# A change to a kernel

A Trainium2 kernel in raw Bass. Each change is traced through the code before it is run; then its result is given, and at the end why.

## The inputs

From the reference program:

~~~python
D_MODEL = 1024
BATCH = 1
SEQ = 2048
DEPTH = 1
HEAD_DIM = 64
ATTN_WIDTH = D_MODEL // 2
N_HEADS = ATTN_WIDTH // HEAD_DIM
N_KV_HEADS = 2
KV_GROUP = N_HEADS // N_KV_HEADS
KV_WIDTH = N_KV_HEADS * HEAD_DIM
WINDOW = 128
ATTN_BLOCK = 128
ROPE_THETA = 10000.0
NEG_INF = -1e30
LRU_WIDTH = D_MODEL - ATTN_WIDTH
LRU_BLOCKS = 8
LRU_BLOCK_DIM = LRU_WIDTH // LRU_BLOCKS
CONV_WIDTH = 4
LRU_C = 8.0
MIX_WIDTH = ATTN_WIDTH + LRU_WIDTH
IN_WIDTH = ATTN_WIDTH + 2 * KV_WIDTH + 2 * LRU_WIDTH
N_EXPERTS = 64
TOP_K = 8
N_GROUPS = 8
TOPK_GROUPS = 4
D_EXPERT = D_MODEL // 4
ROUTED_SCALE = 2.5
MOE_BLOCK = 128
ALPHA = (2.0 * DEPTH) ** 0.25
BETA = (8.0 * DEPTH) ** -0.25
NORM_EPS = 1e-5
kernel_name = "hymba_swa_rglru_moe_deepnorm"
_drawn_inputs = setup_inputs
def setup_inputs(seed: int = 0) -> dict:
    key = jax.random.key(seed)
    ks = jax.random.split(key, 32)
    L = DEPTH
    f32 = jnp.float32
    def nrm(k, shape, scale):
        return jax.random.normal(k, shape, f32) * scale
    u = jax.random.uniform(ks[8], (L, LRU_WIDTH), f32, minval=0.9, maxval=0.999)
    s = u ** (1.0 / LRU_C)
    lam = jnp.log(s) - jnp.log1p(-s)
    return {
        "x": nrm(ks[0], (BATCH, SEQ, D_MODEL), 1.0),
        "w_in": nrm(ks[1], (L, D_MODEL, IN_WIDTH), D_MODEL ** -0.5),
        "conv_w": nrm(ks[2], (L, CONV_WIDTH, LRU_WIDTH), CONV_WIDTH ** -0.5),
        "conv_b": nrm(ks[3], (L, LRU_WIDTH), 0.02),
        "w_rg": nrm(ks[4], (L, LRU_BLOCKS, LRU_BLOCK_DIM, LRU_BLOCK_DIM), LRU_BLOCK_DIM ** -0.5),
        "b_rg": nrm(ks[5], (L, LRU_WIDTH), 0.02),
        "w_ig": nrm(ks[6], (L, LRU_BLOCKS, LRU_BLOCK_DIM, LRU_BLOCK_DIM), LRU_BLOCK_DIM ** -0.5),
        "b_ig": nrm(ks[7], (L, LRU_WIDTH), 0.02),
        "lam": lam,
        "sinks": nrm(ks[9], (L, N_HEADS), 0.5),
        "g_attn": 1.0 + nrm(ks[10], (L, ATTN_WIDTH), 0.02),
        "g_lru": 1.0 + nrm(ks[11], (L, LRU_WIDTH), 0.02),
        "w_out": nrm(ks[12], (L, MIX_WIDTH, D_MODEL), MIX_WIDTH ** -0.5 * BETA),
        "ln1_g": 1.0 + nrm(ks[13], (L, D_MODEL), 0.02),
        "ln1_b": nrm(ks[14], (L, D_MODEL), 0.02),
        "w_router": nrm(ks[15], (L, D_MODEL, N_EXPERTS), D_MODEL ** -0.5),
        "e_bias": nrm(ks[16], (L, N_EXPERTS), 0.01),
        "w_gate": nrm(ks[17], (L, N_EXPERTS, D_MODEL, D_EXPERT), D_MODEL ** -0.5),
        "w_up": nrm(ks[18], (L, N_EXPERTS, D_MODEL, D_EXPERT), D_MODEL ** -0.5),
        "w_down": nrm(ks[19], (L, N_EXPERTS, D_EXPERT, D_MODEL), D_EXPERT ** -0.5 * BETA),
        "ws_gate": nrm(ks[20], (L, D_MODEL, D_EXPERT), D_MODEL ** -0.5),
        "ws_up": nrm(ks[21], (L, D_MODEL, D_EXPERT), D_MODEL ** -0.5),
        "ws_down": nrm(ks[22], (L, D_EXPERT, D_MODEL), D_EXPERT ** -0.5 * BETA),
        "ln2_g": 1.0 + nrm(ks[23], (L, D_MODEL), 0.02),
        "ln2_b": nrm(ks[24], (L, D_MODEL), 0.02),
    }
def setup_inputs(seed=0):
    import zlib
    import numpy as np
    out = dict(_drawn_inputs(seed))
    spreads = {}
    factors = {'b_rg': 4.924, 'b_ig': 4.215, 'sinks': 4.88, 'ln2_g': 2.912, 'ln2_b': 2.849}
    for name, (base, spread) in spreads.items():
        noise = np.random.default_rng([zlib.crc32(name.encode()), seed]).standard_normal(out[name].shape)
        drawn = base * np.exp(spread * noise) if base else spread * noise
        out[name] = __import__('jax').numpy.asarray(drawn.astype(out[name].dtype))
    for name, factor in factors.items():
        out[name] = (out[name] * factor).astype(out[name].dtype)
    return out
~~~

## The kernel

This version passes the check below. Parts that the changes do not touch are left out, as marked.

~~~python
from contextlib import ExitStack
import numpy as np
import concourse.bass as bass
from concourse import mybir
P = 128
D = 1024
SEQ = 2048
TILES = SEQ // P
KC = D // P
HD = 64
HEADS = 8
KVH = 2
# ... lines 13 to 20 left out
GROUPS = TILES // GROUP
EXPERTS = 64
TOP_K = 8
# ... lines 24 to 26 left out
FE = 256
ROUTED_SCALE = 2.5
BLOCKS = SEQ * TOP_K // P + EXPERTS
ROW_W = D + EXPERTS
ROWS = SEQ + P
# ... lines 32 to 36 left out
AHEAD = 4
TURN = 4
WORDS = BLOCKS + AHEAD
NEXT_BIT, RANK_BIT, FIRST_BIT = 6, 12, 19
F = mybir.dt.float32
# ... lines 42 to 48 left out
    def __init__(self, sem, per_turn, lead=0):
        self.sem, self.per_turn, self.lead = sem, per_turn, lead
# ... lines 51 to 55 left out
    def __init__(self, ctx, nc, name, shape, uses, sem, lead=0):
# ... lines 57 to 65 left out
def numbered(names, banks):
    return {n: (banks[i % len(banks)], i // len(banks)) for i, n in enumerate(names)}
def bcast(ap, axis, n):
    pairs = [list(x) for x in ap.ap]
    pairs.insert(axis, [0, n])
    return bass.AP(tensor=ap.tensor, offset=ap.offset, ap=pairs)
def mixer(nc, passed, x, w_in, conv_w, conv_b, w_rg, b_rg, w_ig, b_ig, lam, sinks, g_attn, g_lru,
          ident_h, cos_h, sin_h, mask_h, maskf_h, mixed, ssa, ssl):
    spent = []
    with ExitStack() as ctx:
        def sb(name, shape, dt=F):
            return ctx.enter_context(nc.sbuf_tensor(name, shape, dt))
        def sem(name, per_turn=1):
            spent.append(nc.alloc_semaphore(name=name))
            return Marks(spent[-1], per_turn)
        win = sb("win", [P, KC, IN_W])
        xs = [sb(f"xs{i}", [P, D]) for i in range(GROUP)]
# ... lines 83 to 100 left out
        sp = sb("sp", [P, 8, LC])
        nsink = sb("nsink", [P, HEADS])
        first = sb("first", [P, GROUPS])
        tiny = sb("tiny", [P, 1])
        ones = sb("ones", [P, 1])
# ... lines 106 to 112 left out
        S = sb("S", [P, HEADS, P])
# ... lines 114 to 141 left out
        consts_in = sem("consts_in", 0)
# ... lines 143 to 146 left out
        zeroed = sem("zeroed", 0)
# ... lines 148 to 178 left out
        def _(sp_):
# ... lines 180 to 184 left out
            with nc.allow_non_contiguous_dma("small constants"):
                sp_.dma_start(cos[:], cos_h.rearrange("(n p) d -> p n d", p=P)).then_inc(consts_in.sem, 16)
                sp_.dma_start(sin[:], sin_h.rearrange("(n p) d -> p n d", p=P)).then_inc(consts_in.sem, 16)
                sp_.dma_start(low[:], mask_h).then_inc(consts_in.sem, 16)
                sp_.dma_start(keep[:], maskf_h).then_inc(consts_in.sem, 16)
                sp_.dma_start(cw[:], conv_w[0].rearrange("k (c p) -> p k c", p=P)).then_inc(consts_in.sem, 16)
                for dst, v in ((cb, conv_b), (brg, b_rg), (big, b_ig), (gat, g_attn), (glr, g_lru)):
                    sp_.dma_start(dst, v[0].rearrange("(c p) -> p c", p=P)).then_inc(consts_in.sem, 16)
                sp_.dma_start(nsink[:], bcast(sinks[0], 0, P)).then_inc(consts_in.sem, 16)
                sp_.wait_ge(zeroed.sem, 2)
                for w_, t_ in ((w_rg, wr), (w_ig, wi)):
                    wv = w_[0].rearrange("(c h) i j -> h i c j", h=2)
                    for h in range(2):
                        sp_.dma_start(t_[h * HD:(h + 1) * HD, :, h * HD:(h + 1) * HD], wv[h]).then_inc(consts_in.sem, 16)
            sp_.wait_ge(consts_in.sem, 16 * N_CONST + 32)
# ... lines 200 to 204 left out
            def load_x(t, g):
# ... lines 206 to 208 left out
                with sp_.If(g < GROUPS - 1):
                    row = nc.s_assert_within(((g + 2) & (GROUPS - 1)) * GT + t * P, 0, SEQ - P,
# ... lines 211 to 237 left out
        def _(pool):
            nc.gpsimd.memset(wr[:], 0.0).then_inc(zeroed.sem, 1)
            nc.gpsimd.memset(wi[:], 0.0).then_inc(zeroed.sem, 1)
            pool.wait_ge(zeroed.sem, 2)
# ... lines 242 to 245 left out
            nc.gpsimd.memset(tiny[:], 1e-30).then_inc(zeroed.sem, 1)
            nc.gpsimd.memset(ones[:], 1.0).then_inc(zeroed.sem, 1)
            nc.gpsimd.memset(first[:, 1:], 0.0).then_inc(zeroed.sem, 1)
            nc.gpsimd.memset(first[:, 0:1], NEG).then_inc(zeroed.sem, 1)
# ... lines 250 to 264 left out
        def _(act):
# ... lines 266 to 274 left out
            act.wait_ge(zeroed.sem, 6)
# ... lines 276 to 290 left out
            def prev_scores(t, g, halves=range(2)):
                for r in halves:
                    psS.full.wait(act, g, 2 * t + r + 1)
                    carry_wait(act, passed)
                    bias = first[:, bass.ds(g, 1)] if t == 0 else 0.0
# ... lines 296 to 319 left out
            with act.Fori(0, GROUPS) as g:
# ... lines 321 to 325 left out
                act.wait_ge(consts_in.sem, 16 * N_CONST + 32)
# ... lines 327 to 367 left out
        def _(dve):
            dve.wait_ge(consts_in.sem, 16 * N_CONST + 32)
# ... lines 370 to 378 left out
            def rope_part(part, t, g):
                name, lo, nh = (("q", 0, HEADS), ("kv", HEADS, KVH))[part]
# ... lines 381 to 387 left out
                r0 = R0[:, lo:lo + nh, :].rearrange("p h (s d) -> p h s d", s=2)
                r1 = R1[:, lo:lo + nh, :].rearrange("p h (s d) -> p h s d", s=2)
# ... lines 390 to 413 left out
            def current(t, g, r):
                prev_s.wait(dve, g, 2 * t + r + 1)
                carry_wait(dve, passed)
                nc.vector.copy_predicated(heads_of[r], bcast(bcast(low[:], 1, 2), 1, KVH),
                                          psS.tile[:, :, :, P:2 * P]).then_inc(psS.done.sem, 1)
            def scores_max(t, g):
# ... lines 420 to 426 left out
                nc.vector.tensor_tensor(ds, nm, nsink[:], ALU.subtract).then_inc(ds_s.sem, 1)
# ... lines 428 to 432 left out
            def evac_p(t, g):
                b, u = T[f"p{t}"]
                b.wait_full(dve, g, u)
                nc.vector.tensor_tensor(PTc[:], b.tile[:], bcast(keep[:, 0, :], 1, HEADS), ALU.mult)
                nc.vector.tensor_tensor(PTp[:], b.tile[:], bcast(keep[:, 1, :], 1, HEADS), ALU.mult).then_inc(b.done.sem, 1)
            def evac_o(t, g):
# ... lines 439 to 442 left out
                nc.vector.tensor_tensor(O[:].rearrange("p (h d) -> p h d", h=HEADS),
                                        b.tile[:].rearrange("p (h d) -> p h d", h=HEADS),
                                        bcast(rden, 2, HD), ALU.mult).then_inc(b.done.sem, 1)
            def evac_ot(t, g):
# ... lines 447 to 452 left out
                nc.vector.tensor_tensor(MT[t % 2][:], b.tile[:, 0:4, :], bcast(gat, 2, P), ALU.mult).then_inc(b.done.sem, 1)
            with dve.Fori(0, GROUPS) as g:
# ... lines 455 to 517 left out
                nc.vector.tensor_tensor(XC[:], XC[:], bcast(glr, 2, GT), ALU.mult).then_inc(lrT_s.sem, 1)
# ... lines 519 to 523 left out
        def _(pe):
# ... lines 525 to 607 left out
            with pe.Fori(0, GROUPS) as g:
# ... lines 609 to 616 left out
                pe.wait_ge(consts_in.sem, 16 * N_CONST + 32)
# ... lines 618 to 632 left out
                for t in range(1, GROUP):
                    for n, ks in enumerate((early, late)):
# ... lines 635 to 659 left out
                for t in range(GROUP):
                    for c in (0, LC - 1):
                        m = nc.tensor.matmul(b.tile[:, t:t + 1], A2[:, c, t * P:(t + 1) * P], ones[:, 0:1],
# ... lines 663 to 671 left out
    def wait(self, eng, sem, behind=0, per=1, of=None):
# ... lines 673 to 708 left out
def output_and_route(nc, passed, x, w_out, ln1_g, ln1_b, w_router, e_bias, ident_h, before_h, mixed, ssa, ssl,
                     htab, hT_d, mask, cum, raw_gu, prefetch, row_out, hT_out, spent):
    with ExitStack() as ctx:
        def sb(name, shape, dt=F):
            return ctx.enter_context(nc.sbuf_tensor(name, shape, dt))
        def ps(name, shape):
            return ctx.enter_context(nc.psum_tensor(name, shape, F))
        def sem(name):
            return ctx.enter_context(nc.semaphore(name))
        wo = raw_gu[:].rearrange("p s k n -> p (s k n)").rearrange("p (k n) -> p k n", n=D)
        wo_hi = sb("wo_hi", [P, KC, D], FR)
        wo_lo = sb("wo_lo", [P, KC, D], FR)
        wr = sb("wrouter", [P, KC, EXPERTS])
        ident = sb("ident2", [P, P])
        before = sb("before", [P, EGROUPS, EGROUPS])
        gain = sb("gain1", [P, D])
        bias = sb("bias1", [P, D])
# ... lines 726 to 730 left out
        xt = [sb(f"xt{i}", [P, D]) for i in range(2)]
        mT_hi = [sb(f"mT_hi{i}", [P, KC, P], FR) for i in range(2)]
        mT_lo = [sb(f"mT_lo{i}", [P, KC, P], FR) for i in range(2)]
        xa = sb("xa", [P, D])
        z = sb("z", [P, D])
        zn = sb("zn", [P, D])
        row = [sb(f"row{i}", [P, ROW_W]) for i in range(2)]
# ... lines 738 to 762 left out
        consts_in = sem("consts2_in")
# ... lines 764 to 791 left out
        def _(sp):
# ... lines 793 to 802 left out
            def stores(s):
                s.wait(sp, w_s)
                carry_wait(sp, passed)
                sp.dma_start(htab[bass.ds(s.n * P, P), :], row[s.slot][:]).then_inc(row_out[s.slot], 16)
                s.wait(sp, hT_s)
                carry_wait(sp, passed)
                sp.dma_start(hT_d[bass.ds(s.n, 1)].rearrange("a p k t -> p (a k) t"),
                             hT[s.slot][:]).then_inc(hT_out[s.slot], 16)
# ... lines 811 to 821 left out
        def _(pool):
            nc.gpsimd.memset(eps[:], EPS).then_inc(consts_set, 1)
            nc.gpsimd.memset(nhalf[:], -0.5).then_inc(consts_set, 1)
            nc.gpsimd.memset(cum[:, 0, :], 0.0).then_inc(consts_set, 1)
# ... lines 826 to 833 left out
            def low(s):
                s.wait(pool, mhi_s)
                carry_wait(pool, passed)
                nc.gpsimd.tensor_tensor(mT_lo[s.slot][:], mT[s.slot][:], mT_hi[s.slot][:], ALU.subtract).then_inc(mlo_s, 1)
            two_deep(pool, TILES, low, rsqrt)
        @block.scalar
        def _(act):
            with nc.allow_non_contiguous_dma("small constants"):
                act.dma_start(wr[:], w_router[0].rearrange("(k p) n -> p k n", p=P)).then_inc(consts_in, 16)
                act.dma_start(ident[:], ident_h).then_inc(consts_in, 16)
                act.dma_start(before[:], bcast(before_h, 0, P)).then_inc(consts_in, 16)
                act.dma_start(gain[:], bcast(ln1_g[0], 0, P)).then_inc(consts_in, 16)
                act.dma_start(bias[:], bcast(ln1_b[0], 0, P)).then_inc(consts_in, 16)
                act.dma_start(ebias[:], bcast(e_bias[0], 0, P)).then_inc(consts_in, 16)
# ... lines 848 to 850 left out
            def high(s):
                s.wait_slot(act, mixed_in, per=16)
                if not isinstance(s.n, int) or s.n >= 2:
                    act.wait_ge(proj_s, (s.n - 1) * 2)
                nc.scalar.activation(mT_hi[s.slot][:], mT[s.slot][:], ACT.Copy).then_inc(mhi_s, 1)
            for c in range(KC):
                act.wait_ge(wo_in[c // 2], 16)
                nc.scalar.activation(wo_hi[:, c, :], wo[:, c, :], ACT.Copy).then_inc(wohi_s, 1)
                if c == 0:
                    high(Step(0, 0))
            def head(s):
                if not (isinstance(s.n, int) and s.n == TILES - 1):
                    high(s.next())
# ... lines 864 to 869 left out
            def turned(s):
                s.wait(act, hTps_s)
                act.wait_ge(hT_out[s.slot], 16 * s.turn)
# ... lines 873 to 879 left out
        def _(dve):
# ... lines 881 to 883 left out
            for c in range(KC):
                dve.wait_ge(wohi_s, c + 1)
                nc.vector.tensor_tensor(wo_lo[:, c, :], wo[:, c, :], wo_hi[:, c, :], ALU.subtract).then_inc(wolo_s, 1)
            dve.wait_ge(consts_in, 16 * 6)
# ... lines 888 to 910 left out
            def gain_bias(s):
                s.wait(dve, zn_s)
                dve.wait_ge(row_out[s.slot], 16 * s.turn)
                nc.vector.tensor_tensor(row[s.slot][:, 0:D], zn[:], gain[:], ALU.mult).then_inc(zg_s, 1)
                s.wait(dve, zg_s)
                nc.vector.tensor_tensor(row[s.slot][:, 0:D], row[s.slot][:, 0:D], bias[:], ALU.add).then_inc(h_s, 1)
            def chain(s, done):
                def link(ins):
                    nonlocal done
                    done += 1
                    ins.then_inc(topk_s, 1)
                    dve.wait_ge(topk_s, s.n * TOPK_STEPS + done)
                    return done
# ... lines 924 to 932 left out
            def group_order(s):
                link = chain(s, 2)
                link(nc.vector.tensor_tensor(gs[:], g8[:, :, 0], g8[:, :, 1], ALU.add))
                gj = bcast(gs[:], 1, EGROUPS)
                gi = bcast(gs[:], 2, EGROUPS)
# ... lines 938 to 941 left out
            def choose(s):
# ... lines 943 to 946 left out
                link(nc.vector.tensor_tensor(msel[:].rearrange("p (g e) -> p g e", g=EGROUPS),
                                             sel[:].rearrange("p (g e) -> p g e", g=EGROUPS),
                                             bcast(gm[:], 2, EG_SIZE), ALU.mult))
                link(nc.vector.tensor_tensor(msel[:].rearrange("p (g e) -> p g e", g=EGROUPS),
                                             msel[:].rearrange("p (g e) -> p g e", g=EGROUPS),
                                             bcast(gneg[:], 2, EG_SIZE), ALU.add))
# ... lines 953 to 958 left out
                nc.vector.tensor_tensor(cum[:, bass.ds(s.n + 1, 1), :].rearrange("p a e -> p (a e)"),
                                        cum[:, bass.ds(s.n, 1), :].rearrange("p a e -> p (a e)"), m, ALU.add).then_inc(wt_s, 1)
# ... lines 961 to 966 left out
                nc.vector.tensor_scalar(row[s.slot][:, D:ROW_W], wts[:], wrec[:], ROUTED_SCALE,
# ... lines 968 to 970 left out
        def _(pe):
# ... lines 972 to 980 left out
            def half(s, acc, k0, h):
                for n, (left, right) in enumerate(((mT_hi, wo_hi), (mT_hi, wo_lo), (mT_lo, wo_hi))):
                    if n == 2 and k0 == 0 and h == 0:
                        s.wait(pe, mlo_s)
                    for k in range(4):
                        m = nc.tensor.matmul(acc[:, h, :], left[s.slot][:, k0 + k, :], right[:, k0 + k, h * 512:(h + 1) * 512],
# ... lines 987 to 990 left out
            def turn(s):
                pe.wait_ge(consts_in, 16 * 6)
# ... lines 993 to 1004 left out
def place_and_share(nc, ident_h, tri_h, token_h, blockno_h, iota_h, pad_h, mask, cum, dpf, dbf, tv, table, n_turns, idx,
                    shared_in, raw_gu, raw_d, htab, hT_d, acc, prefetch_first, prefetch_second, row_out, hT_out):
    with ExitStack() as ctx:
        def sb(name, shape, dt=F):
            return ctx.enter_context(nc.sbuf_tensor(name, shape, dt))
        def ps(name, shape):
            return ctx.enter_context(nc.psum_tensor(name, shape, F))
        def sem(name):
            return ctx.enter_context(nc.semaphore(name))
        BF = mybir.dt.bfloat16
        s_gu = sb("s_gu", [P, 2, KC, 2 * FE], FR)
        s_d = sb("s_d", [P, 2, FE // P, D], FR)
        tri = sb("tri", [P, P], BF)
        ones = sb("ones3", [P, P], BF)
        maskb = sb("maskb", [P, TILES, EXPERTS], BF)
        cumb = sb("cumb", [P, TILES + 1, EXPERTS], BF)
        trif = sb("trif", [P, P])
        ident = sb("ident3", [P, P])
        token = sb("token", [P, TILES])
        blockno = sb("blockno", [P, 2])
        iota = sb("iota", [P, BLOCKS])
        pad = sb("pad", [P, 1])
# ... lines 1027 to 1029 left out
        one = sb("one", [P, EXPERTS])
# ... lines 1031 to 1046 left out
        hT_lo = [sb(f"hT_lo{i}", [P, KC, P], FR) for i in range(2)]
        h = [sb(f"h4_{i}", [P, D]) for i in range(2)]
        sg = sb("sg", [P, FE])
        H = [sb(f"H4_{i}", [P, FE]) for i in range(2)]
        HT_hi = sb("HT4_hi", [P, FE // P, P], FR)
        HT_lo = sb("HT4_lo", [P, FE // P, P], FR)
        out = [sb(f"out4_{i}", [P, D]) for i in range(2)]
        OP = [sb(f"OP{i}", [P, TOP_K, P], FR) for i in range(2)]
# ... lines 1055 to 1061 stand in the diff
        psG = [ps(f"psG{i}", [P, 2 * FE]) for i in range(2)]
        psH = ps("psH", [P, 512])
        psY = ps("psY", [P, 2, 512])
        consts_in = sem("consts3_in")
        late_in = sem("late3_in")
        seq = sem("place_seq")
# ... lines 1068 to 1073 stand in the diff
        row_s = sem("row_s")
        shared_hi_s = sem("shared_hi_s")
        shared_lo_s = sem("shared_lo_s")
        pads_out = sem("pads_out")
        hThi_s = sem("hThi4_s")
        hTlo_s = sem("hTlo4_s")
        hT_in = [sem(f"hT4_in{i}") for i in range(2)]
# ... lines 1081 to 1092 left out
        idx_s = sem("idx_s")
        gu_pieces = [(raw_gu[:, 1, 2 * c:2 * c + 2, :], s_gu[:, 0, 2 * c:2 * c + 2, :], s_gu[:, 1, 2 * c:2 * c + 2, :]) for c in range(KC // 2)]
        d_pieces = [(raw_d[:, 1, c, :], s_d[:, 0, c, :], s_d[:, 1, c, :]) for c in range(FE // P)]
        PIECES = len(gu_pieces) + len(d_pieces)
        block = ctx.enter_context(nc.Block())
        @block.sync
        def _(sp):
            def load_hT(n):
                sp.wait_ge(hT_out[n % 2], 16 * (n // 2 + 1))
                if n >= 2:
                    sp.wait_ge(hTlo_s, n - 1)
                sp.dma_start(hT[n % 2][:], hT_d[n]).then_inc(hT_in[n % 2], 16)
            def load_h(n):
                sp.wait_ge(row_out[n % 2], 16 * (n // 2 + 1))
                if n >= 2:
                    sp.wait_ge(out_s, n - 1)
                sp.dma_start(h[n % 2][:], htab[n * P:(n + 1) * P, 0:D]).then_inc(h_in[n % 2], 16)
            def store(n):
                sp.wait_ge(out_s, n + 1)
# ... lines 1112 to 1126 stand in the diff
            sp.wait_ge(shared_hi_s, PIECES)
            sp.wait_ge(shared_lo_s, PIECES)
            prefetch_second(sp)
            for n in range(TILES):
                store(n)
                if n + 2 < TILES:
                    load_h(n + 2)
                if n + 4 < TILES:
# ... lines 1135 to 1152 stand in the diff
                if n >= 2:
                    act.wait_ge(gu_s, n - 1)
                nc.scalar.activation(hT_hi[n % 2][:], hT[n % 2][:], ACT.Copy).then_inc(hThi_s, 1)
            def silu(n):
                act.wait_ge(gu_s, n + 1)
                if n:
                    act.wait_ge(H_s, n)
                nc.scalar.activation(sg[:], psG[n % 2][:, 0:FE], ACT.Silu).then_inc(silu_s, 1)
            def high_HT(n):
                act.wait_ge(HTps_s, n + 1)
# ... lines 1163 to 1172 stand in the diff
            silu(0)
            for n in range(TILES):
                if n + 2 < TILES:
                    high(n + 2)
                if n + 1 < TILES:
                    silu(n + 1)
                high_HT(n)
        @block.vector
        def _(dve):
            done = [0]
            def link(ins):
                done[0] += 1
                ins.then_inc(seq, 1)
                dve.wait_ge(seq, done[0])
            def low(n):
                dve.wait_ge(hThi_s, n + 1)
                nc.vector.tensor_tensor(hT_lo[n % 2][:], hT[n % 2][:], hT_hi[n % 2][:], ALU.subtract).then_inc(hTlo_s, 1)
# ... lines 1190 to 1194 left out
            def low_HT(n):
                dve.wait_ge(HThi_s, n + 1)
                nc.vector.tensor_tensor(HT_lo[:], psH[:, 0:FE].rearrange("p (a b) -> p a b", a=2), HT_hi[:],
                                        ALU.subtract).then_inc(HTlo_s, 1)
            def one_hot(n):
                if n >= 2:
                    dve.wait_ge(disp_s, n - 1)
                for k in range(TOP_K):
                    nc.vector.tensor_scalar(OP[n % 2][:, k, :], iota[:, 0:P], dpf[:, n, k:k + 1], None, ALU.is_equal)
                    last = nc.vector.tensor_scalar(OB[n % 2][:, k, :], iota[:], dbf[:, n, k:k + 1], tv[:, n, k:k + 1],
                                                   ALU.is_equal, ALU.mult)
                last.then_inc(hot_s, 1)
            def finish(n):
                dve.wait_ge(y_s, n + 1)
# ... lines 1209 to 1214 stand in the diff
            def expert_starts():
                dve.wait_ge(count_s, 1)
                link(nc.vector.tensor_scalar(nbi[:], psC[:, 0:EXPERTS], float(P - 1), None, ALU.add))
                link(nc.vector.tensor_scalar(nbj[:], nbi[:], 7, None, ALU.arith_shift_right))
                link(nc.vector.tensor_copy(nb[:], nbj[:]))
                link(nc.vector.tensor_tensor_scan(out=bend[:], data0=one[:], data1=nb[:], initial=0.0, op0=ALU.mult, op1=ALU.add))
                link(nc.vector.tensor_tensor(bs[:], bend[:], nb[:], ALU.subtract))
                link(nc.vector.tensor_scalar(bst[:], bs[:], float(P), 1.0, ALU.mult, ALU.add))
            def positions():
                dve.wait_ge(count_s, 3)
                nc.vector.tensor_tensor(dm, psRank[:], bcast(bst[:], 1, TILES), ALU.add).then_inc(dm_s, 1)
                dve.wait_ge(dm_s, 1)
                link(nc.vector.tensor_tensor(dm, dm, mask[:], ALU.mult))
                for n in range(TILES):
                    last = nc.vector.max(d8[:, n, :], dm[:, n, :])
                link(last)
                link(nc.vector.tensor_scalar(di[:], d8[:], -1.0, None, ALU.add))
                link(nc.vector.tensor_scalar(dj[:], di[:], P - 1, None, ALU.bitwise_and))
# ... lines 1233 to 1245 stand in the diff
                link(nc.vector.tensor_reduce(be[:, 0, j:j + 1], cmp[:], AX.X, ALU.add))
                link(nc.vector.tensor_scalar(cmp[:], bs[:], bclamp[:, j:j + 1], None, ALU.is_le))
                link(nc.vector.tensor_tensor(cmp[:], cmp[:], used[:], ALU.mult))
                link(nc.vector.tensor_reduce(be[:, 1, j:j + 1], cmp[:], AX.X, ALU.add))
                link(nc.vector.tensor_scalar(cmp[:], rank[:], be[:, 1, j:j + 1], None, ALU.is_le))
                link(nc.vector.tensor_reduce(be[:, 2, j:j + 1], cmp[:], AX.X, ALU.add))
                link(nc.vector.tensor_scalar(cmp[:], bs[:], blockno[:, j:j + 1], None, ALU.is_equal))
# ... lines 1253 to 1261 left out
                                                        op0=ALU.mult, op1=ALU.add))
                nc.vector.scalar_tensor_tensor(out=code[:], in0=be[:, 3, :], scalar=float(1 << FIRST_BIT), in1=at,
                                               op0=ALU.mult, op1=ALU.add).then_inc(be_s, 1)
            def write_table():
                dve.wait_ge(row_s, 2)
                nc.vector.tensor_copy(table[:, 0:WORDS], psC[0:1, 0:WORDS])
                nc.vector.memset(table[:, WORDS:WORDS + W_SLOTS], 0)
# ... lines 1269 to 1285 stand in the diff
                    low(n + 2)
                if n + 1 < TILES:
                    product(n + 1)
                low_HT(n)
                one_hot(n)
                finish(n)
                if n == 4:
                    ranks_of_used()
                elif n in (5, 6):
                    block_words(n - 5)
                elif n == 7:
                    codes()
                elif n == 9:
# ... lines 1299 to 1321 stand in the diff
                            pe.wait_ge((shared_hi_s, None, shared_lo_s)[part], k // 2 + 1)
                        m = nc.tensor.matmul(psG[n % 2][:], left[n % 2][:, k, :], s_gu[:, right, k, :],
# ... lines 1324 to 1330 stand in the diff
                for c in range(2):
                    m = nc.tensor.transpose(psH[:, c * P:(c + 1) * P], H[n % 2][:, c * P:(c + 1) * P], ident[:])
                m.then_inc(HTps_s, 1)
# ... lines 1334 to 1340 stand in the diff
                    m = nc.tensor.matmul(psD[:, 0:BLOCKS], OP[n % 2][:, k, :], OB[n % 2][:, k, :], start=False, stop=False,
                                         skip_group_check=True)
                m.then_inc(disp_s, 1)
            def down(n):
                if n:
                    pe.wait_ge(out_s, n)
                else:
                    pe.wait_ge(shared_hi_s, PIECES)
                    pe.wait_ge(shared_lo_s, PIECES)
                pe.wait_ge(HThi_s, n + 1)
                for hf in range(2):
                    for part, (left, right) in enumerate(((HT_hi, 0), (HT_hi, 1), (HT_lo, 0))):
                        if part == 2 and hf == 0:
                            pe.wait_ge(HTlo_s, n + 1)
                        for c in range(2):
                            m = nc.tensor.matmul(psY[:, hf, :], left[:, c, :], s_d[:, right, c, hf * 512:(hf + 1) * 512],
# ... lines 1357 to 1371 left out
            nc.tensor.matmul(psD[:, 0:BLOCKS], zr[:, 0:P], zr[:], start=False, stop=True, skip_group_check=True).then_inc(disp_s, 1)
# ... lines 1373 to 1375 left out
def experts(nc, passed, w_gate, w_up, w_down, ident_h, htab, acc, table, n_turns, idx, wgu, wd, loaded):
    with ExitStack() as ctx:
        def sb(name, shape, dt=F):
            return ctx.enter_context(nc.sbuf_tensor(name, shape, dt))
        def ps(name, shape):
            return ctx.enter_context(nc.psum_tensor(name, shape, F))
        def sem(name):
            return ctx.enter_context(nc.semaphore(name))
# ... lines 1384 to 1386 left out
        d_hi = sb("d_hi", [P, 2, FE // P, D], FR)
        d_lo = sb("d_lo", [P, 2, FE // P, D], FR)
        ident = sb("ident5", [P, P])
        xg = [sb(f"xg{i}", [P, ROW_W]) for i in range(2)]
# ... lines 1391 to 1397 left out
        y = [sb(f"y5_{i}", [P, D]) for i in range(2)]
# ... lines 1399 to 1427 left out
        def load(eng, ap, high):
            _, v = nc.values_load_multi_w_load_instructions(
                ap, engines=[eng.engine], min_val=0, max_val=high,
                skip_runtime_bounds_check_because="the tables hold block counts and expert numbers clamped on the chip")
            return v
        def within(v, low, high):
            return nc.s_assert_within(v, low, high, skip_runtime_bounds_check_because="the table's fields have these ranges")
        class Entry:
# ... lines 1436 to 1445 left out
            def first(self):
                return self.word >> FIRST_BIT
        def entries(eng, first, n):
            ap = table[0:1, first:first + n] if isinstance(first, int) else table[0:1, bass.ds(first, n)]
            return [Entry(v) for v in load(eng, ap, (1 << FIRST_BIT + 1) - 1)]
        GU_SPLITS = 2
        def parts(raw, slot):
            def piece(t, at, k):
                return t[:, bass.ds(at, 1) if not isinstance(at, int) else slice(at, at + 1), k, :].rearrange("p a k n -> p (a k) n")
            for t, hi, lo, k in ((wgu, gu_hi, gu_lo, slice(0, HALF)), (wgu, gu_hi, gu_lo, slice(HALF, KC)),
                                 (wd, d_hi, d_lo, slice(0, FE // P))):
                yield piece(t, raw, k), piece(hi, slot, k), piece(lo, slot, k)
        def when_first(eng, entry, body):
            with eng.If(entry.first() > 0):
# ... lines 1460 to 1466 left out
        def turns(eng, body):
            nt = eng.value_load(n_turns[0:1, 0:1], min_val=0, max_val=BLOCKS // TURN)
            with eng.Fori(0, BLOCKS // TURN) as i:
# ... lines 1470 to 1475 left out
        def _(sp):
            with sp.Fori(0, EXPERTS // W_SLOTS - 1) as i:
                for s in range(W_SLOTS):
                    e = i * W_SLOTS + W_SLOTS + s
                    before = sp.value_load(table[0:1, bass.ds(e + WORDS, 1)], min_val=0, max_val=EXPERTS)
# ... lines 1481 to 1493 left out
        def _(pool):
            def gather(b, slot, nth):
                nc.gpsimd.tensor_copy(gi[slot][:], idx[:, bass.ds(b, 1)] if not isinstance(b, int) else idx[:, b:b + 1]).then_inc(gi_s, 1)
                pool.wait_ge(gi_s, nth)
                carry_wait(pool, passed)
                nc.gpsimd.indirect_dma_start(out=xg[slot][:], out_offset=None, in_=htab,
                                             in_offset=bass.IndirectOffsetOnAxis(ap=gi[slot][:, 0:1], axis=0)).then_inc(x_in[slot], 16)
            for b in range(AHEAD):
# ... lines 1502 to 1505 left out
            def body(i):
                for n, s, k in steps(i):
# ... lines 1508 to 1510 left out
                    gather(s.n + AHEAD, k, s.n + AHEAD + 1)
                    nc.gpsimd.tensor_copy(si[k][:], idx[:, bass.ds(s.n, 1)]).then_inc(si_s, 1)
# ... lines 1513 to 1517 left out
                    nc.gpsimd.indirect_dma_start(out=acc, out_offset=bass.IndirectOffsetOnAxis(ap=si[k][:, 0:1], axis=0),
                                                 in_=y[k][:], in_offset=None, compute_op=ALU.add).then_inc(added[k], 16)
            nt = turns(pool, body)
            for k in range(2):
                pool.wait_ge(added[k], nt * (16 * TURN // 2))
                pool.wait_ge(x_in[k], nt * (16 * TURN // 2) + 16 * AHEAD // 2)
            carry_wait(pool, passed)
        @block.scalar
        def _(act):
# ... lines 1527 to 1531 left out
            def high(src, dst, done):
                carry_wait(act, passed)
                nc.scalar.activation(dst, src, ACT.Copy).then_inc(done, 1)
# ... lines 1535 to 1538 left out
            pieces = list(parts(within(e & 1, 0, 1), 0))
            for src, hi, lo in pieces[0:2]:
                high(src, hi, guhi_s)
            def split_gate_up(entry, before):
# ... lines 1543 to 1547 left out
                for src, hi, lo in list(parts(within(e & 1, 0, 1), 1 - entry.slot()))[0:2]:
                    high(src, hi, guhi_s)
            def split_down(entry, before):
# ... lines 1551 to 1554 left out
                for src, hi, lo in list(parts(within(e & 1, 0, 1), 1 - entry.slot()))[2:]:
                    high(src, hi, dhi_s)
# ... lines 1557 to 1562 left out
            high(*pieces[2][0:2], dhi_s)
# ... lines 1564 to 1582 left out
        def _(dve):
            def evac_x(h, nth, slot):
                dve.wait_ge(xhi_s[h], nth)
                at = slice(h * HALF, (h + 1) * HALF)
                nc.vector.tensor_tensor(xT_lo[slot][:, at, :], psX[h][:], xT_hi[slot][:, at, :], ALU.subtract).then_inc(xlo_s[h], 1)
            def low(n, src, hi, dst):
                nc.vector.tensor_tensor(dst, src, hi, ALU.subtract).then_inc(dlo_s if n == 2 else gulo_s, 1)
            block0, block1 = entries(dve, 0, 2)
            pieces = list(parts(within(block0.expert() & 1, 0, 1), 0))
            def split_first(n):
                dve.wait_ge(*((dhi_s, 1) if n == 2 else (guhi_s, n + 1)))
                carry_wait(dve, passed)
                low(n, *pieces[n])
            split_first(0)
            split_first(1)
            def split(entry, n):
                raw = within(entry.next() & 1, 0, 1)
                src, hi, lo = list(parts(raw, 1 - entry.slot()))[n]
# ... lines 1601 to 1605 left out
                low(n, src, hi, lo)
            def pair_weight(entry, slot, gathered):
                dve.wait_ge(x_in[slot], gathered * 16)
                carry_wait(dve, passed)
                nc.vector.tensor_copy(pairw[slot][:], xg[slot][:, bass.ds(entry.expert() + D, 1)]).then_inc(pairw_s, 1)
# ... lines 1611 to 1630 left out
            def body(i):
                nexts = entries(dve, i * TURN + 1, TURN + 1)
                for n, s, k in steps(i):
                    s.wait(dve, HThi_s)
                    nc.vector.tensor_tensor(HT_lo[:], psH[:, 0:FE].rearrange("p (a b) -> p a b", a=2), HT_hi[:],
                                            ALU.subtract).then_inc(HTlo_s, 1)
# ... lines 1637 to 1649 left out
        def _(pe):
# ... lines 1651 to 1655 left out
            def gate_up_high(nth, slot, entry):
# ... lines 1657 to 1663 left out
                for n, right in enumerate((gu_hi, gu_lo)):
# ... lines 1665 to 1698 left out
            def body(i):
                words = entries(pe, i * TURN, TURN + 2)
                for n, s, k in steps(i):
# ... lines 1702 to 1709 left out
                    for h in range(2):
                        for part, (left, right) in enumerate(((HT_hi, d_hi), (HT_hi, d_lo), (HT_lo, d_hi))):
# ... lines 1712 to 1731 left out
def final_norm(nc, passed, ln2_g, ln2_b, acc, out):
    PAIRS = TILES // 2
    with ExitStack() as ctx:
        def sb(name, shape, dt=F):
            return ctx.enter_context(nc.sbuf_tensor(name, shape, dt))
        def sem(name):
            return ctx.enter_context(nc.semaphore(name))
        gain = sb("gain6", [P, D])
        bias = sb("bias6", [P, D])
        nhalf = sb("nhalf6", [P, 1])
        z = sb("z6", [P, TILES, D])
        o = sb("o6", [P, TILES, D])
        junk = sb("junk6", [P, D])
# ... lines 1745 to 1753 left out
        gain_ps = ctx.enter_context(nc.psum_tensor("gain6_ps", [P, D], F))
        bias_ps = ctx.enter_context(nc.psum_tensor("bias6_ps", [P, D], F))
# ... lines 1756 to 1774 left out
        def _(sp):
            for t in range(TILES):
                sp.dma_start(z[:, t, :], acc[t * P:(t + 1) * P, :]).then_inc(z_in[t], 16)
# ... lines 1778 to 1782 left out
        def _(pool):
# ... lines 1784 to 1786 left out
            def link(ins):
                done[0] += 1
                ins.then_inc(small_s, 1)
                pool.wait_ge(small_s, done[0])
# ... lines 1791 to 1798 left out
            def odd_mean(g):
                pool.wait_ge(total_s, g + 1)
                nc.gpsimd.tensor_scalar(nmean[:, g:g + 1], total[:, g:g + 1], -1.0 / D, None, ALU.mult).then_inc(nmean_s, 1)
            def odd(g):
                pool.wait_ge(square_s, g + 1)
                pool.wait_ge(nmean_s, g + 1)
                link(nc.gpsimd.tensor_scalar(ve[:, 2 * g + 1:2 * g + 2], square[:, g:g + 1], 1.0 / D, EPS, ALU.mult, ALU.add))
# ... lines 1806 to 1819 left out
        def _(act):
            with nc.allow_non_contiguous_dma("small constants"):
                act.dma_start(gain[:], bcast(ln2_g[0], 0, P)).then_inc(gain_in, 16)
                act.dma_start(bias[:], bcast(ln2_b[0], 0, P)).then_inc(bias_in, 16)
# ... lines 1824 to 1875 left out
def decoder_layer(nc, x, w_in, conv_w, conv_b, w_rg, b_rg, w_ig, b_ig, lam, sinks, g_attn, g_lru, w_out,
                  ln1_g, ln1_b, w_router, e_bias, w_gate, w_up, w_down, ws_gate, ws_up, ws_down, ln2_g, ln2_b,
                  ident_h, cos_h, sin_h, mask_h, maskf_h, before_h, tri_h, token_h, blockno_h, iota_h, pad_h, out):
    mixed = nc.dram_tensor("mixed", [TILES, P, KC, P], F).ap()
    htab = nc.dram_tensor("htab", [ROWS, ROW_W], F).ap()
    hT_d = nc.dram_tensor("hT_d", [TILES, P, KC, P], F).ap()
    acc = nc.dram_tensor("acc", [ROWS, D], F).ap()
    with ExitStack() as ctx:
        def sb(name, shape, dt=F):
            return ctx.enter_context(nc.sbuf_tensor(name, shape, dt))
        ssa = sb("ssa", [P, TILES])
        ssl = sb("ssl", [P, TILES])
        idx = sb("idx", [P, WORDS], I32)
        table = sb("table", [1, WORDS + W_SLOTS + EXPERTS], I32)
# ... lines 1890 to 1894 left out
        raw_d = sb("raw_d", [P, W_SLOTS, FE // P, D])
        loaded = [ctx.enter_context(nc.semaphore(n)) for n in ("gate_in", "up_in", "down_in")]
        shared_in = ctx.enter_context(nc.semaphore("shared_in"))
        row_out = [ctx.enter_context(nc.semaphore(f"row_out{i}")) for i in range(2)]
        hT_out = [ctx.enter_context(nc.semaphore(f"hT_out{i}")) for i in range(2)]
# ... lines 1900 to 1907 left out
        with ExitStack() as routing:
            def sbr(name, shape):
                return routing.enter_context(nc.sbuf_tensor(name, shape, F))
            mask = sbr("mask", [P, TILES, EXPERTS])
            cum = sbr("cum", [P, TILES + 1, EXPERTS])
# ... lines 1913 to 1915 left out
            output_and_route(nc, passed, x, w_out, ln1_g, ln1_b, w_router, e_bias, ident_h, before_h, mixed,
                             ssa[:], ssl[:], htab, hT_d, mask, cum, raw_gu, prefetch_shared, row_out, hT_out, spent)
            place_and_share(nc, ident_h, tri_h, token_h, blockno_h, iota_h, pad_h, mask, cum, dpf, dbf, tv, table, n_turns, idx,
                            shared_in, raw_gu, raw_d, htab, hT_d, acc, prefetch_first, prefetch_second, row_out, hT_out)
        experts(nc, passed, w_gate, w_up, w_down, ident_h, htab, acc, table, n_turns, idx, raw_gu, raw_d, loaded)
        final_norm(nc, passed, ln2_g, ln2_b, acc, out)
def shape_constants():
    f = np.float32
    inv = (10000.0 ** (-np.arange(0, HD, 2) / HD)).astype(f)
    ang = np.arange(SEQ, dtype=f)[:, None] * inv[None, :]
# ... lines 1926 to 1928 left out
    return {
# ... lines 1930 to 1935 left out
        "tri_h": np.stack([i[:, None] < i[None, :], np.ones((P, P), bool)], 1).astype(f),
        "token_h": (np.arange(TILES)[None, :] * P + i[:, None] - SEQ).astype(f),
        "blockno_h": np.stack([i, i + P], 1).astype(f),
        "iota_h": np.arange(BLOCKS, dtype=f),
        "pad_h": (SEQ + i)[:, None].astype(f),
# ... lines 1941 to 1944 left out
_OUTS = [((1, SEQ, D), "float32")]
def kernel(**inputs):
# ... lines 1947 to 1957 left out
    for i, (shape, dtype) in enumerate(_OUTS):
# ... lines 1959 to 1964 left out
~~~

## The check

Each version is built for the chip and then run in the instruction-level simulator with its race detector on. The run must end, and the outputs must be finite and agree with the reference within bounds. A version can fail by a data race, a semaphore race, a deadlock, NaN or inf, wrong values, a read of memory that it has not written, or a refusal by the build. The simulator fills memory that was never written with NaN and refuses most reads of bytes that still belong to an earlier tile.

## Change 1, to the kernel above

~~~diff
--- before.py
+++ after.py
@@ -1055,7 +1055,7 @@
         OB = [sb(f"OB{i}", [P, TOP_K, BLOCKS], FR) for i in range(2)]
         zr = sb("zr", [P, BLOCKS], FR)
         dm = out[1][:].rearrange("p (t e) -> p t e", e=EXPERTS)
-        zeros = cum[:, 0, :]
+        zeros = out[0]
         psRank = ps("psRank", [P, TILES, EXPERTS])
         psD = psRank[:, 0:8, :].rearrange("p t e -> p (t e)")
         psC = ps("psC", [P, 512])
@@ -1068,6 +1068,7 @@
         cast_s = sem("cast_s")
         tri_s = sem("tri_s")
         zr_s = sem("zr_s")
+        zeroed = sem("zeroed4")
         count_s = sem("count_s")
         dm_s = sem("dm_s")
         be_s = sem("be_s")
@@ -1112,15 +1113,14 @@
                 sp.dma_start(acc[n * P:(n + 1) * P, :], out[n % 2][:]).then_inc(acc_out[n % 2], 16)
             load_hT(0)
             sp.dma_start(trif[:], tri_h[:, 0, :]).then_inc(consts_in, 16)
-            sp.dma_start(token[:], token_h).then_inc(consts_in, 16)
+            load_hT(1)
             sp.dma_start(ident[:], ident_h).then_inc(consts_in, 16)
-            load_hT(1)
             load_h(0)
             load_h(1)
-            sp.dma_start(htab[SEQ:ROWS, :].rearrange("p (a b) -> p a b", b=EXPERTS),
-                         bcast(zeros, 1, ROW_W // EXPERTS)).then_inc(pads_out, 16)
-            sp.dma_start(acc[SEQ:ROWS, :].rearrange("p (a b) -> p a b", b=EXPERTS),
-                         bcast(zeros, 1, D // EXPERTS)).then_inc(pads_out, 16)
+            sp.wait_ge(zeroed, 1)
+            sp.dma_start(htab[SEQ:ROWS, 0:D], zeros[:]).then_inc(pads_out, 16)
+            sp.dma_start(htab[SEQ:ROWS, D:ROW_W], zeros[:, 0:EXPERTS]).then_inc(pads_out, 16)
+            sp.dma_start(acc[SEQ:ROWS, :], zeros[:]).then_inc(pads_out, 16)
             prefetch_first(sp)
             load_hT(2)
             load_hT(3)
@@ -1135,18 +1135,16 @@
                     load_hT(n + 4)
             for k in range(2):
                 sp.wait_ge(acc_out[k], 16 * TILES // 2)
-            sp.wait_ge(pads_out, 32)
+            sp.wait_ge(pads_out, 48)
         @block.gpsimd
         def _(pool):
-            for n, (raw, hi, lo) in enumerate(gu_pieces + d_pieces):
-                pool.wait_ge(shared_hi_s, n + 1)
-                nc.gpsimd.tensor_tensor(lo, raw, hi, ALU.subtract).then_inc(shared_lo_s, 1)
-            pool.wait_ge(shared_lo_s, PIECES)
+            pool.dma_start(token[:], token_h).then_inc(late_in, 16)
+            pool.dma_start(iota[:], bcast(iota_h, 0, P)).then_inc(late_in, 16)
+            pool.dma_start(blockno[:], blockno_h).then_inc(late_in, 16)
+            pool.dma_start(pad[:], pad_h).then_inc(late_in, 16)
+            nc.gpsimd.memset(zeros[:], 0.0).then_inc(zeroed, 1)
         @block.scalar
         def _(act):
-            act.dma_start(iota[:], bcast(iota_h, 0, P)).then_inc(late_in, 16)
-            act.dma_start(blockno[:], blockno_h).then_inc(late_in, 16)
-            act.dma_start(pad[:], pad_h).then_inc(late_in, 16)
             nc.scalar.activation(cumb[:], cum[:], ACT.Copy).then_inc(cast_s, 1)
             def high(n):
                 act.wait_ge(hT_in[n % 2], 16 * (n // 2 + 1))
@@ -1163,10 +1161,11 @@
                 if n:
                     act.wait_ge(y_s, n)
                 nc.scalar.activation(HT_hi[:], psH[:, 0:FE].rearrange("p (a b) -> p a b", a=2), ACT.Copy).then_inc(HThi_s, 1)
-            high(0)
             act.wait_ge(shared_in, 16 * 3)
-            for raw, hi, lo in gu_pieces:
+            for n, (raw, hi, lo) in enumerate(gu_pieces):
                 nc.scalar.activation(hi, raw, ACT.Copy).then_inc(shared_hi_s, 1)
+                if n == 1:
+                    high(0)
             high(1)
             for raw, hi, lo in d_pieces:
                 nc.scalar.activation(hi, raw, ACT.Copy).then_inc(shared_hi_s, 1)
@@ -1209,6 +1208,8 @@
                 dve.wait_ge(h_in[n % 2], 16 * (n // 2 + 1))
                 if n >= 2:
                     dve.wait_ge(acc_out[n % 2], 16 * (n // 2))
+                elif n == 0:
+                    dve.wait_ge(pads_out, 48)
                 nc.vector.scalar_tensor_tensor(out=out[n % 2][:], in0=h[n % 2][:], scalar=ALPHA,
                                                in1=psY[:].rearrange("p a b -> p (a b)"),
                                                op0=ALU.mult, op1=ALU.add).then_inc(out_s, 1)
@@ -1233,13 +1234,13 @@
                 link(nc.vector.tensor_copy(dpf[:], dj[:]))
                 link(nc.vector.tensor_scalar(dj[:], di[:], 7, None, ALU.arith_shift_right))
                 link(nc.vector.tensor_copy(dbf[:], dj[:]))
-                dve.wait_ge(consts_in, 48)
+                dve.wait_ge(late_in, 64)
                 link(nc.vector.tensor_tensor(tv[:], bcast(token[:], 2, 8), dpf[:], ALU.subtract))
             def ranks_of_used():
                 link(nc.vector.tensor_scalar(used[:], nb[:], 0.0, None, ALU.is_gt))
                 link(nc.vector.tensor_tensor_scan(out=rank[:], data0=one[:], data1=used[:], initial=0.0, op0=ALU.mult, op1=ALU.add))
                 link(nc.vector.tensor_scalar(last_block[:, 0:1], bend[:, EXPERTS - 1:EXPERTS], -1.0, None, ALU.add))
-                dve.wait_ge(late_in, 48)
+                dve.wait_ge(late_in, 64)
                 link(nc.vector.tensor_scalar(bclamp[:], blockno[:], last_block[:, 0:1], None, ALU.min))
             def block_words(j):
                 link(nc.vector.tensor_scalar(cmp[:], bend[:], bclamp[:, j:j + 1], None, ALU.is_le))
@@ -1269,17 +1270,25 @@
                 nc.vector.tensor_copy(table[:, WORDS + W_SLOTS:], rank[0:1, :])
                 link(nc.vector.tensor_scalar(rowi[:, 0:1], bend[0:1, EXPERTS - 1:EXPERTS], TURN - 1.0, None, ALU.add))
                 link(nc.vector.tensor_scalar(n_turns[:, 0:1], rowi[:, 0:1], TURN.bit_length() - 1, None, ALU.arith_shift_right))
+            def split_low(pieces, first):
+                for n, (raw, hi, lo) in enumerate(pieces):
+                    dve.wait_ge(shared_hi_s, first + n + 1)
+                    nc.vector.tensor_tensor(lo, raw, hi, ALU.subtract).then_inc(shared_lo_s, 1)
             nc.vector.tensor_copy(maskb[:], mask[:]).then_inc(cast_s, 1)
             nc.vector.memset(ones[:], 1.0).then_inc(cast_s, 1)
-            link(nc.vector.memset(one[:], 1.0))
+            nc.vector.memset(one[:], 1.0).then_inc(zr_s, 1)
+            dve.wait_ge(zeroed, 1)
+            nc.vector.tensor_copy(zr[:], zeros[:, 0:BLOCKS]).then_inc(zr_s, 1)
+            dve.wait_ge(consts_in, 32)
+            nc.vector.tensor_copy(tri[:], trif[:]).then_inc(tri_s, 1)
+            dve.wait_ge(zr_s, 1)
+            expert_starts()
             low(0)
-            expert_starts()
-            dve.wait_ge(consts_in, 48)
-            nc.vector.tensor_copy(tri[:], trif[:]).then_inc(tri_s, 1)
-            nc.vector.tensor_copy(zr[:].rearrange("p (a b) -> p a b", b=EXPERTS), bcast(zeros, 1, BLOCKS // EXPERTS)).then_inc(zr_s, 1)
+            split_low(gu_pieces, 0)
+            positions()
             low(1)
-            positions()
-            dve.wait_ge(late_in, 48)
+            split_low(d_pieces, len(gu_pieces))
+            dve.wait_ge(late_in, 64)
             product(0)
             for n in range(TILES):
                 if n + 2 < TILES:
@@ -1299,23 +1308,26 @@
                     write_table()
             dve.wait_ge(disp_s, TILES + 1)
             nc.vector.tensor_scalar(idx[:, 0:BLOCKS], psD[:, 0:BLOCKS], pad[:], None, ALU.add).then_inc(idx_s, 1)
-            nc.vector.tensor_scalar(idx[:, BLOCKS:WORDS], zeros[:, 0:AHEAD], pad[:], None, ALU.add).then_inc(idx_s, 1)
+            nc.vector.tensor_scalar(idx[:, BLOCKS:WORDS], zr[:, 0:AHEAD], pad[:], None, ALU.add).then_inc(idx_s, 1)
         @block.tensor
         def _(pe):
             pe.wait_ge(cast_s, 3)
             nc.tensor.matmul(psC[:, 0:EXPERTS], ones[:], cumb[:, TILES, :], start=True, stop=True).then_inc(count_s, 1)
-            pe.wait_ge(tri_s, 1)
-            for hf in range(2):
-                t8 = slice(hf * 8, hf * 8 + 8)
-                o = psRank[:, t8, :].rearrange("p t e -> p (t e)")
-                nc.tensor.matmul(o, tri[:], maskb[:, t8, :].rearrange("p t e -> p (t e)"), start=True, stop=False)
-                nc.tensor.matmul(o, ones[:], cumb[:, t8, :].rearrange("p t e -> p (t e)"), start=False, stop=True).then_inc(count_s, 1)
+            def row_ranks():
+                pe.wait_ge(tri_s, 1)
+                for hf in range(2):
+                    t8 = slice(hf * 8, hf * 8 + 8)
+                    o = psRank[:, t8, :].rearrange("p t e -> p (t e)")
+                    nc.tensor.matmul(o, tri[:], maskb[:, t8, :].rearrange("p t e -> p (t e)"), start=True, stop=False)
+                    nc.tensor.matmul(o, ones[:], cumb[:, t8, :].rearrange("p t e -> p (t e)"), start=False, stop=True).then_inc(count_s, 1)
             def gate_up(n):
                 pe.wait_ge(hThi_s, n + 1)
                 if n >= 2:
                     pe.wait_ge(H_s, n - 1)
                 for part, (left, right) in enumerate(((hT_hi, 0), (hT_lo, 0), (hT_hi, 1))):
                     if part == 1:
+                        if n == 0:
+                            row_ranks()
                         pe.wait_ge(hTlo_s, n + 1)
                     for k in range(KC):
                         if n == 0 and k % 2 == 0 and part != 1:
@@ -1324,7 +1336,7 @@
                                              start=(part == 0 and k == 0), stop=(part == 2 and k == KC - 1))
                 m.then_inc(gu_s, 1)
             def turn_H(n):
-                pe.wait_ge(consts_in, 48)
+                pe.wait_ge(consts_in, 32)
                 pe.wait_ge(H_s, n + 1)
                 if n:
                     pe.wait_ge(HTlo_s, n)
@@ -1334,7 +1346,7 @@
             def dispatch(n):
                 if n == 0:
                     pe.wait_ge(dm_s, 1)
-                    pe.wait_ge(zr_s, 1)
+                    pe.wait_ge(zr_s, 2)
                     nc.tensor.matmul(psD[:, 0:BLOCKS], zr[:, 0:P], zr[:], start=True, stop=False, skip_group_check=True)
                 pe.wait_ge(hot_s, n + 1)
                 for k in range(TOP_K):
~~~

### Trace

1. Hunks in diff order.
   - `zeros` becomes `out[0]` instead of `cum[:, 0, :]`.
   - A semaphore `zeroed4` is added.
   - On SP, `token` leaves the queue, `load_hT(1)` moves up, and the pads become three DMAs from `zeros` behind `wait_ge(zeroed, 1)`. The end wait is 48.
   - On Pool, the six low-part subtractions go; four constant DMAs onto `late_in` and a memset of `zeros` come in.
   - On ACT, three constant DMAs go, and `high(0)` moves behind the second gate/up piece.
   - In DVE `finish`, tile 0 waits for `pads_out` 48.
   - DVE waits on `late_in` become 64.
   - The DVE prologue is reordered, with `split_low` added; the `idx` tail reads `zr`.
   - On PE, `row_ranks` moves inside `gate_up(0)`, `turn_H` waits for 32, and `dispatch` waits for `zr_s` 2.

2. `zeros`: who writes it before its first read? `nc.gpsimd.memset(zeros[:], 0.0).then_inc(zeroed, 1)` fills all 128 x 1024 floats of `out[0]`. The readers are three SP DMAs behind `sp.wait_ge(zeroed, 1)` and the `zr` copy behind `dve.wait_ge(zeroed, 1)`. `zeroed` has one increment, so the value 1 is unambiguous. Pool may write SBUF, and the tile is plain float32.

3. Pads: do the three DMAs cover what the two covered? `htab[SEQ:ROWS, 0:D]` takes 1024 columns and `D:ROW_W` takes 64, together 1088 = ROW_W and disjoint. `acc[SEQ:ROWS, :]` takes 1024. Shapes agree with `zeros[:]` and `zeros[:, 0:EXPERTS]`, and the innermost runs are contiguous. 3 x 16 = 48 matches both waits.

4. Is `out[0]` overwritten while the pads still read it? `finish(0)` is its next writer. It takes `elif n == 0: dve.wait_ge(pads_out, 48)` before `scalar_tensor_tensor(out=out[n % 2][:], ...)`. As the Trainium skill's DMA page states, only the full increment of each DMA means its data has landed; 48 is the full count of all three. The remaining reader, the `zr` copy, is on DVE itself and lies many cross-engine waits earlier. For n = 2, the wait is `acc_out[0]` 16 as before. The late `idx` tail would have read a tile holding layer output; it now reads `zr[:, 0:AHEAD]`, which nobody rewrites. `dm` is `out[1]`, so it does not meet `zeros`.

5. Does the early Pool write into `out[0]` meet a previous phase's bytes? Row and hT stores of that phase are counted by semaphores carried into this one, so the question matters. The end of that phase's SP section and several allocations are left out, so nothing printed shows an overlap. Summing the tiles puts `out[0]` roughly over the old `mT_hi` and `mT_lo` tiles, which are engine operands rather than store sources. Other tiles of this phase, such as `maskb` and `cumb`, are also written without any wait at the start. No failure follows from printed lines.

6. `late_in`: `token`, `iota`, `blockno` and `pad` give 64, all from the Pool queue. Readers: `tv` in `positions` behind 64, `bclamp` behind 64 and `block_words` after it, `one_hot` after the wait of 64 before `product(0)`, and the `idx` writes later still. Plain copies with a broadcast source are legal on that queue. No printed 48 remains on this semaphore.

7. `consts_in`: `trif` and `ident` give 32. The `tri` copy and `turn_H` wait for 32. Waiting for the total means neither DMA's partial increments can pass for the other's. `token` is no longer read behind this semaphore. Closed.

8. `zr_s`: `one` increments to 1, the `zr` copy to 2, both on DVE, whose queue is strict FIFO by the Trainium skill's PSUM page. `dve.wait_ge(zr_s, 1)` covers `one` before the scan in `expert_starts`; the PE's wait for 2 covers `zr`. Could 1 be met by the copy without the memset? The two run in order on one engine, so no. Dropping one `link` also shifts `seq`, but `done[0]` counts only emitted links, so each wait still matches its own increment.

9. `split_low` on DVE: piece n waits for `shared_hi_s` n+1, and writes `lo`, an FR tile as `hT_lo` already is on DVE. The count runs 1 to 4 over gate/up, then 5 and 6. PE part 2 at k = 0, 2, 4, 6 waits for `shared_lo_s` 1 to 4; `down(0)` waits for 6. `prefetch_second` overwrites the raw slot only after both counts are 6, so DVE's raw reads are finished.

10. Is there a cycle at the start? ACT: `cumb`, pieces 1 and 2, `high(0)`, pieces 3 and 4, `high(1)`, pieces 5 and 6, `silu(0)`. Before `silu(0)` it needs only loads already on their way. DVE: `expert_starts` needs `count_s` 1, which PE gives after `cast_s` 3 (two from DVE, one from ACT). `low(0)` needs `hThi_s` 1. `split_low` needs hi 4. `positions` needs `count_s` 3.

11. PE in `gate_up(0)`: part 0 waits for hi 1 to 4, all given by ACT alone. At part 1, `row_ranks` waits for `tri_s` 1, already given by DVE, and raises `count_s` to 3 before the `hTlo_s` wait. Thus DVE's `positions` is released. Part 2 needs lo 1 to 4, which DVE issued before `positions`. Then `low(1)`, d pieces, `product(0)`: `gu_s` 1 needs none of these. No cycle.

12. SP: `load_hT(2)` waits for `hTlo_s` 1 and `load_hT(3)` for 2, met by `low(0)` and `low(1)`. Its pad DMAs need only Pool's memset. In the middle, n = 5 proceeds through unchanged loop lines; at the end n = 15 stores and the three final waits are met.

13. PSUM: `row_ranks` interrupts the open group in `psG[0]`. `psRank` is 16 x 64 x 4 = 4096 bytes, two banks, each half exactly 512 columns. The Trainium skill confines a `first_mm` clear to its own bank, so `psG[0]` keeps its sums. DVE reads `psRank` only after `count_s` 3, and `psD` reuses its first bank only after `dm_s` 1. The total is still 2+1+2+1+2 = 8 banks.

14. Weighing: SBUF does not grow, counts balance, and the new order has a consistent start. The riskiest new access is the reuse of `out[0]` as the zero source, closed by `dve.wait_ge(pads_out, 48)` in `finish(0)`. What stays open is only the unseen overlay with the previous phase. The forecast is a pass.

Verdict before the run: it passes the check (chance of passing: 85 in 100).

### Result

The version failed with a data race.

~~~text
RaceCondition: Single-core race (core 0)
WRITE(zr) without proper synchronization with prior op READ(row1) that updates row_out1 to 128, but this WRITE only waited on row_out1 >= 112. The prior op is SDMA packets on HWDGE queue of SP (qSPDynamicHW) engines 0,1,2,3,4,5,6,7,8,9,10,11,12,13,14,15 (#140 on engine 0).
Prior Instruction I-1758 :  SP DMACopy out=[dt.float32@htab_set+2088960:[[1088, 128], [1, 1088]]] in=[dt.float32@row1_set:[[1088, 128], [1, 1088]]] queue=qSPDynamicHW mode=Copy oob_is_err=True cce_op=AluOpType.bypass single_packet=False ant_dge_precooked=True  update:S[row_out1]+=16
Current Instruction I-3045 : DVE TensorCopy wait:S[zeroed4]>=1 out=[dt.float32r@zr_set:[[192, 128], [1, 192]]] in=[dt.float32@out4_0_set:[[1024, 128], [1, 192]]]  update:S[zr_s]++1
~~~

## Trying a fix

The message says that the DVE copy into `zr` overwrites bytes an SP DMA may still read from `row1`, the old phase's store to `htab`. That store brings `row_out1` to 128; the copy is covered only to 112, likely from `gain_bias` at turn 7 (16 x 7). `zr` shares bytes with `row1`. Before the change the copy followed `dve.wait_ge(consts_in, 48)`. Those constants sit behind the row stores on the SP rings, and a later packet's write follows an earlier packet's read. The change moved the copy ahead of its `consts_in` wait; `zeroed` proves only Pool's memset. The repair must order the copy after those reads. Putting the wait for 32 first restores this: `trif` and `ident` each span 128 partitions, so all 16 engines.

~~~diff
--- before.py
+++ after.py
@@ -1279,6 +1279,6 @@
             nc.vector.memset(one[:], 1.0).then_inc(zr_s, 1)
             dve.wait_ge(zeroed, 1)
+            dve.wait_ge(consts_in, 32)
             nc.vector.tensor_copy(zr[:], zeros[:, 0:BLOCKS]).then_inc(zr_s, 1)
-            dve.wait_ge(consts_in, 32)
             nc.vector.tensor_copy(tri[:], trif[:]).then_inc(tri_s, 1)
             dve.wait_ge(zr_s, 1)
~~~

The full count of 32 proves both SP constant loads complete on every ring that read `row1`, so the `zr` write is ordered. Neither load depends on DVE work of this phase, so no cycle arises, and counts and space stay unchanged. The remaining risk is a second overlay: Pool's memset of `out[0]`, likely over the old `mT_hi` and `mT_lo` operands, or its constant DMAs. Those are engine operands rather than store sources, so a pass is expected. Chance of passing: 87 in 100.

The patched version passed the check.

The pass confirms that the wait for `consts_in` 32 orders the `zr` write after the `row1` read; the patched version was not run on a chip. It cures the fault and gives up only the `zr` copy's head start over the `trif` and `ident` loads. Pool's memset of `out[0]` still waits for no store. That it meets only engine operands was a guess at left-out lines, though no race was reported.

## Why change 1 failed

The rule, from the message and the Trainium skill's DMA page: a source may be overwritten only after its DMA's full count, or after equivalent ordering. Before the change, `low(0)` and the wait for `consts_in` 48 gave `zr` such ordering, through SP loads queued behind the row stores.

On a chip (not run) zeros could enter `htab` rows 1920 to 2047, if the write came early enough.

The trace in hindsight. Step 8 stopped too early. Its counts hold, but it took `nc.vector.tensor_copy(zr[:], zeros[:, 0:BLOCKS])` only as an increment of `zr_s`, and never asked whose bytes `zr` covers or which waits the moved line had lost. Step 7 likewise closed `consts_in` after checking only the readers of its constants, not the `zr` write that its old wait of 48 had also ordered. Step 5 put that question to `out[0]` and closed it with a rough placement over `mT_hi` and `mT_lo` whose sum is not shown, and with `maskb` and `cumb` being written early too. Other tiles written early say nothing about `zr`'s address.

The printed code held the warning. The routing phase's `stores` reads `row[s.slot]` by DMA, and `load_h` still waits on `row_out` in this phase, so those stores may be in flight when it begins. The diff moves the copy ahead of both `low(0)` and the `consts_in` wait. The patched version puts only the second back in front of the copy, and that was enough.

Step 14 named the reuse of `out[0]` as the riskiest access and treated the overlay as a remainder. The counts of 48, 64 and 32, the start order and the eight PSUM banks recount correctly.

To carry over. When a first write to a phase's SBUF tile moves earlier past waits, check whether those waits also ordered it after the previous phase's DMA stores, which may still be reading the reused bytes.
